# A change to a kernel

A Trainium2 kernel in raw Bass. Each change is traced through the code before it is run; then its result is given, and at the end why.

## The inputs

From the reference program:

~~~python
D_MODEL = 1024
BATCH = 1
SEQ = 2048
DEPTH = 2
GRID_W = 64
CTX_LEN = 256
D_MIX = 1024
FOUR_GROUPS = 4
FOUR_DIM = 64
D_FOUR = FOUR_GROUPS * FOUR_DIM
NA_HEADS = 6
NA_HEAD_DIM = 64
D_NA = NA_HEADS * NA_HEAD_DIM
NA_KH = 8
NA_KW = 16
GLA_HEADS = 4
GLA_DK = 48
GLA_DV = 96
D_GLA_K = GLA_HEADS * GLA_DK
D_GLA_V = GLA_HEADS * GLA_DV
GLA_RANK = 16
GLA_TAU = 16.0
GLA_CHUNK = 64
ROPE_BASE = 10000.0
EPS = 1e-6
IN_SIZES = (D_FOUR, D_FOUR, D_NA, D_NA, D_NA, D_NA, D_GLA_K, D_GLA_K, D_GLA_V, D_GLA_V, GLA_RANK, GLA_RANK)
D_IN = sum(IN_SIZES)
IN_SPLITS = tuple(int(s) for s in np.cumsum(IN_SIZES)[:-1])
_first_inputs = first_inputs
_narrow_inputs = first_inputs
DEPTH_2 = 1
N_HEADS = 8
HEAD_DIM = 64
ATTN_WIDTH = N_HEADS * HEAD_DIM
DILATIONS = ((128, 1), (512, 4), (2048, 16))
BLK = 128
ROPE_THETA = 10000.0
GMLP_GROUPS = 4
GMLP_WIDTH = D_MODEL // 2
GMLP_GROUP_DIM = GMLP_WIDTH // GMLP_GROUPS
CHUNK = 128
IN_COLS = 4 * ATTN_WIDTH + 3 * GMLP_WIDTH
def setup_inputs(seed=0):
    out = dict(first_inputs(seed))
    for name, value in second_inputs(seed + 1).items():
        if name != "x":
            out[name + "_2"] = value
    return out
def setup_inputs(seed=0):
    import zlib
    import numpy as np
    out = dict(_drawn_inputs(seed))
    spreads = {}
    factors = {'ctx': 3.016,
     'q_norm_2': 8.0,
     'k_norm_2': 8.0,
     'ln_v_g_2': 5.587,
     'ln_v_b_2': 6.109,
     'b_spatial_2': 2.918,
     'g_ple_2': 2.861,
     'b_ple_gate_2': 2.991}
    for name, (base, spread) in spreads.items():
        noise = np.random.default_rng([zlib.crc32(name.encode()), seed]).standard_normal(out[name].shape)
        drawn = base * np.exp(spread * noise) if base else spread * noise
        out[name] = __import__('jax').numpy.asarray(drawn.astype(out[name].dtype))
    for name, factor in factors.items():
        out[name] = (out[name] * factor).astype(out[name].dtype)
    return out
~~~

## The kernel

This version passes the check below. Parts that the changes do not touch are left out, as marked.

~~~python
import math
import numpy as np
import concourse.bass as bass
from concourse import mybir
from contextlib import contextmanager
F32 = mybir.dt.float32
F32R = mybir.dt.float32r
I32 = mybir.dt.int32
ALU = mybir.AluOpType
ACT = mybir.ActivationFunctionType
AX = mybir.AxisListType
D = 1024
# ... lines 13 to 19 left out
D_FOUR, D_NA, D_GK, D_GV = 256, 384, 192, 384
NA_H, NA_D = 6, 64
# ... lines 22 to 27 left out
TM = 1024 + D_NA + D_GV
# ... lines 29 to 35 left out
class Phase:
    def __init__(self, nc, name):
        self.nc, self.name = nc, name
    def sb(self, name, shape, dt=F32):
        return self.nc.alloc_sbuf_tensor(f"{self.name}_{name}", list(shape), dt)
    def ps(self, name, shape=(128, 512)):
        return self.nc.alloc_psum_tensor(f"{self.name}_{name}", list(shape), F32)
    def sem(self, name):
        return self.nc.alloc_semaphore(f"{self.name}_{name}")
# ... lines 45 to 60 left out
def ada_phase(nc, l, io, keep):
    with phase(nc, "ada") as P:
# ... lines 63 to 67 left out
        acc = [P.ps(f"acc{n}") for n in range(6)]
        tp = P.ps("tp")
# ... lines 70 to 73 left out
        with nc.Block() as block:
# ... lines 75 to 90 left out
            def _(pe):
# ... lines 92 to 99 left out
                for j in range(2 * KC):
                    last = nc.tensor.transpose(tp[:, 2 * j:2 * j + 2], arow[:, j * 128:(j + 1) * 128],
                                               keep["ident"][0:2, 0:2])
# ... lines 103 to 116 left out
def norm_transpose(P, nc, src, hT, ident, eps, groups, scale_of, shift_of, pre=None, copied=None):
# ... lines 118 to 124 left out
    tp = [P.ps(f"ntp{b}") for b in range(4)]
# ... lines 126 to 136 left out
    with nc.Block() as block:
        @block.sync
        def _(sp):
# ... lines 140 to 143 left out
            for g, n in enumerate(groups):
# ... lines 145 to 164 left out
        def act_evac(act, g):
            n = groups[g]
            for k in range(1, KC, 2):
# ... lines 168 to 172 left out
                act.activation(hT.hi[:, k, 512 * g:512 * g + 128 * n], tm[k % 4][:, 0:128 * n], ACT.Copy).then_inc(hi_ok[1], 1)
        @block.scalar
        def _(act):
            for g, n in enumerate(groups):
# ... lines 177 to 230 left out
        def _(pe):
            for g, n in enumerate(groups):
                pe.wait_ge(xn_ok, g + 1)
                for k in range(KC):
# ... lines 235 to 237 left out
                    for t in range(n):
                        last = nc.tensor.transpose(tp[k % 4][:, t * 128:(t + 1) * 128],
                                                   xb[g % 3][:, t, k * 128:(k + 1) * 128], ident[:, :])
                    last.then_inc(tp_ok, 1)
                nc.tensor.drain().then_inc(x_free, 1)
def project_cm(P, nc, hT, w, dst, n_chunks):
# ... lines 244 to 247 left out
    acc = [P.ps(f"acc{b}") for b in range(len(TT))]
# ... lines 249 to 259 left out
    with nc.Block() as block:
# ... lines 261 to 281 left out
        def _(pe):
            pe.drain().then_inc(mm_ok, 2 * len(TT))
            def body(i, j):
                c = 2 * i + j
                pe.wait_ge(w_ok, c + 2)
                for n, (t0, tn) in enumerate(TT):
# ... lines 288 to 294 left out
        def _(dve):
# ... lines 296 to 304 left out
            def body(i, j):
# ... lines 306 to 309 left out
                for n, (t0, tn) in enumerate(TT):
# ... lines 311 to 315 left out
        def _(act):
            act.drain().then_inc(ev_act, nA)
            def body(i, j):
                c = 2 * i + j
                act.wait_ge(z_out[j], 16 * i + 1)
                for n, (t0, tn) in enumerate(TT):
                    if n % 2:
                        act.wait_ge(mm_ok, len(TT) * (c + 2) + n + 1)
                        act.activation(zo[j][:, t0:t0 + tn], acc[n][:, 0:tn], ACT.Copy).then_inc(ev_act, 1)
            both(act, body)
def project_tm(P, nc, hT, w, dst, widths, funcs, tiles, heads=None):
# ... lines 327 to 330 left out
    acc = [P.ps(f"tacc{b}") for b in range(3)]
# ... lines 332 to 334 left out
    units = {n: u for u, n in enumerate(c * tiles + t for c in range(n_chunks) if funcs[c] is None for t in range(tiles))}
    mm_ok, ev = [P.sem(s) for s in ("tmm_ok", "tev")]
    with nc.Block() as block:
        @block.sync
        def _(sp):
# ... lines 340 to 347 left out
            for c in range(n_chunks):
                if c + 1 < n_chunks:
                    load(c + 1)
                for t in range(tiles):
                    n = c * tiles + t
                    if n in units:
                        heads.finished(sp, units[n])
# ... lines 355 to 375 left out
        def _(dve):
# ... lines 377 to 389 left out
            for c in range(n_chunks):
                for t in range(tiles):
# ... lines 392 to 394 left out
                    if n in units:
                        heads.dve(dve, units[n], acc[n % 3], zo[n % 3], ev, z_out[n % 3], 16 * (n // 3))
        @block.gpsimd
        def _(pool):
# ... lines 399 to 404 left out
            for c in range(n_chunks):
                for t in range(tiles):
# ... lines 407 to 409 left out
                    if n in units:
                        heads.pool(pool, units[n], zo[n % 3], z_out[n % 3], 16 * (n // 3))
        @block.scalar
        def _(act):
            if heads:
                heads.tables_act(act)
            for c in range(n_chunks):
                for t in range(tiles):
                    n = c * tiles + t
                    act.wait_ge(mm_ok, n + 1)
                    if n in units:
                        heads.act(act, units[n], acc[n % 3])
# ... lines 422 to 425 left out
class Neighbourhood:
    def __init__(self, P):
        self.q = P.sb("q", [128, 3, LT])
        self.kk = P.sb("k", [128, 3, LT])
        self.t2 = P.sb("t2", [128, NA_H, 15, GRID])
        self.ti = P.sb("ti", [128, NA_H, 9 * GRID + LC])
# ... lines 432 to 435 left out
    def load(self, eng, l, io):
# ... lines 437 to 442 left out
        for s in range(2):
            for h in range(NA_H):
# ... lines 445 to 458 left out
    def bias(self, nc, dve):
# ... lines 460 to 463 left out
        nc.vector.tensor_tensor(t2[:, :, :, :].rearrange("p h r c -> p (h r) c"), t2[:, :, :, :].rearrange("p h r c -> p (h r) c"),
                                self.cmask[:, None, :].to_broadcast([128, NA_H * 15, GRID]), ALU.add)
# ... lines 466 to 471 left out
def fourier_phase(nc, l, io, keep, na):
    with phase(nc, "four") as P:
# ... lines 474 to 483 left out
        acc = [P.ps(f"acc{b}") for b in range(6)]
        fx_in, w_in, d1_in, d2_in, w2_mm, w2_ok, ab_mm, ab_dve, ab_act, y_mm, y_ev, o_mm, o_ev = [P.sem(s) for s in (
            "fx_in", "w_in", "d1_in", "d2_in", "w2_mm", "w2_ok", "ab_mm", "ab_dve", "ab_act", "y_mm", "y_ev",
            "o_mm", "o_ev")]
# ... lines 488 to 493 left out
        with nc.Block() as block:
# ... lines 495 to 513 left out
            def _(pool):
                na.clear(nc, pool)
                na.scale(nc, pool)
                for n in range(NO):
                    pool.wait_ge(o_ev, n + 1)
                    if n < 16:
                        dst = io["mix"][0:LX, 0:256].rearrange("(a b c) d -> b a c d", a=16, b=16)[n, :, :, :]
                        pool.dma_start(dst, fo[n % 3][:, :]).then_inc(o_out[n % 3], 16)
                    else:
                        pool.dma_start(io["mix"][LX + (n - 16) * 128:LX + (n - 15) * 128, 0:256],
                                       fo[n % 3][:, :]).then_inc(o_out[n % 3], 16)
                for j in range(3):
                    pool.wait_ge(o_out[j], 16 * (NO // 3))
            @block.tensor
            def _(pe):
                pe.wait_ge(w_in, 32)
                for m in range(2):
                    for cs in range(2):
                        for k in range(2):
                            last = nc.tensor.matmul(acc[m][:, cs * 256:(cs + 1) * 256], dch[:, cs, k, m * 128:(m + 1) * 128],
                                                    wf[:, k, :], start=(k == 0), stop=(k == 1))
                last.then_inc(w2_mm, 1)
                pe.wait_ge(w2_ok, 1)
                pe.wait_ge(fx_in, 16)
                for t in range(NAB):
                    if t >= 2:
                        pe.wait_ge(ab_act if t % 2 else ab_dve, t // 2)
                    for k in range(2):
                        lhs = fx[:, k, t:LX:N2] if t < N2 else fx[:, k, LX + (t - N2) * 128:LX + (t - N2 + 1) * 128]
                        last = nc.tensor.matmul(acc[2 + t % 2][:, :], lhs, w2[:, k, :], start=(k == 0), stop=(k == 1))
                    last.then_inc(ab_mm, 1)
                pe.wait_ge(d1_in, 16)
                pe.wait_ge(ab_dve, NAB // 2)
                pe.wait_ge(ab_act, NAB // 2)
                for t in range(N2):
                    if t >= 2:
                        pe.wait_ge(y_ev, t - 1)
                    b = acc[4 + t % 2]
                    nc.tensor.matmul(b[:, 0:256], d1[:, t, 0, :], ab[:, t, 0:256], start=True, stop=False)
                    nc.tensor.matmul(b[:, 0:256], d1[:, t, 2, :], ab[:, t, 256:512], start=False, stop=True)
                    nc.tensor.matmul(b[:, 256:512], d1[:, t, 1, :], ab[:, t, 0:256], start=True, stop=False)
                    nc.tensor.matmul(b[:, 256:512], d1[:, t, 0, :], ab[:, t, 256:512], start=False, stop=True).then_inc(y_mm, 1)
                pe.wait_ge(d2_in, 32)
                for n in range(NO):
                    if n >= 2:
                        pe.wait_ge(o_ev, n - 1)
                    b = acc[n % 2]
                    if n < 16:
                        pe.wait_ge(yi_in[n // 4], 16)
                        nc.tensor.matmul(b[:, 0:256], d2[:, 0, :], ab[:, n, 0:256], start=True, stop=False)
                        last = nc.tensor.matmul(b[:, 0:256], d2[:, 1, :], ab[:, n, 256:512], start=False, stop=True)
                    else:
                        for k in range(2):
                            for cs in range(2):
                                last = nc.tensor.matmul(b[:, 0:256], dc[:, cs, k, (n - 16) * 128:(n - 15) * 128],
                                                        ab[:, N2 + k, cs * 256:(cs + 1) * 256],
                                                        start=(k + cs == 0), stop=(k + cs == 2))
                    last.then_inc(o_mm, 1)
            @block.vector
            def _(dve):
                dve.wait_ge(w2_mm, 1)
                nc.vector.tensor_copy(w2[:, 0, :], acc[0][:, :])
                nc.vector.tensor_copy(w2[:, 1, :], acc[1][:, :]).then_inc(w2_ok, 1)
                for t in range(0, NAB, 2):
                    dve.wait_ge(ab_mm, t + 1)
                    nc.vector.tensor_copy(ab[:, t, :], acc[2][:, :]).then_inc(ab_dve, 1)
                na.bias(nc, dve)
                for n in range(NO):
                    dve.wait_ge(o_mm, n + 1)
                    if n >= 3:
                        dve.wait_ge(o_out[n % 3], 16 * (n // 3))
                    nc.vector.tensor_copy(fo[n % 3][:, :], acc[n % 2][:, 0:256]).then_inc(o_ev, 1)
            @block.scalar
            def _(act):
                for t in range(1, NAB, 2):
                    act.wait_ge(ab_mm, t + 1)
                    act.activation(ab[:, t, :], acc[3][:, :], ACT.Copy).then_inc(ab_act, 1)
                for t in range(N2):
                    act.wait_ge(y_mm, t + 1)
                    if t >= 4:
                        act.wait_ge(y_out[t % 4], 16 * (t // 4))
                    act.activation(yo[t % 4][:, :], acc[4 + t % 2][:, :], ACT.Copy).then_inc(y_ev, 1)
def neighbourhood_phase(nc, l, io, keep, na):
    with phase(nc, "na") as P:
# ... lines 598 to 612 stand in the diff
            w0 = min(max(2 * i - 4, 0), ROWS - KH)
            inner = 2 <= i < ROWS // 2 - 2
            tiles.append((128 * i, w0, 9 if inner else 8, w0 - 2 * i + 7, inner))
        for i in range(LC // 128):
# ... lines 617 to 622 stand in the diff
            out = [(0, j, 128, j * 128, w0 // 2 + j) for j in range(wl // 128)]
            out += [(1, j, 128, wl + j * 128, NX + j) for j in range(2)]
            if wl % 128:
                out.append((1, 2, 64, wl - 64, w0 // 2 + wl // 128))
            return out
        with nc.Block() as block:
            @block.sync
            def _(sp):
                sp.dma_start(v[:, :, :], io["ztm"][:, 1024:1024 + D_NA].rearrange("(t p) c -> p t c", p=128)).then_inc(v_in, 16)
                for i, t in enumerate(tiles):
                    sp.wait_ge(o_ev, i + 1)
                    sp.dma_start(io["mix"][t[0]:t[0] + 128, 256:640], o[i % 2][:, :]).then_inc(o_out[i % 2], 16)
                for j in range(2):
                    sp.wait_ge(o_out[j], 16 * (len(tiles) // 2))
            @block.tensor
            def _(pe):
                def score_pair(p):
                    i, c = units[2 * p][0], units[2 * p][1] // 2
                    tok, w0, nr, _, _ = tiles[i]
                    if p >= 1:
                        pe.wait_ge(m_ok, 2 * p)
                    wl = nr * GRID
                    spans = [(a, min(a + 512, wl), w0 * GRID + a) for a in range(0, wl, 512)] + [(wl, wl + 256, LX)]
                    for a, b, k0 in spans:
                        for h in range(2):
                            last = nc.tensor.matmul(sp_ps[h][:, a:b], q[64 * h:64 * h + 64, c, tok:tok + 128],
                                                    kk[64 * h:64 * h + 64, c, k0:k0 + b - a], start=True, stop=True)
                    last.then_inc(s_mm, 1)
                def transposes(n):
                    i, h = units[n]
                    pe.wait_ge(e_ok, n + 1)
                    ks = key_tiles(i)
                    if n >= 1:
                        pe.wait_ge(ta_ev, n)
                    local = [x for x in ks if x[0] == 0]
                    for _, j, nk, c0, _ in local:
                        last = nc.tensor.transpose(tpa[0:nk, j * 128:(j + 1) * 128], s_sb[n % 3][:, c0:c0 + nk], keep["ident"][:, :])
                    (last if local else pe.drain()).then_inc(ta_mm, 1)
                    if n >= 1:
                        pe.wait_ge(tb_ev, n)
                    for bk, j, nk, c0, _ in ks:
# ... lines 664 to 691 stand in the diff
                    i, h = units[n]
                    _, _, nr, b0, inner = tiles[i]
                    wl = nr * GRID
                    dve.wait_ge(s_mm, n // 2 + 1)
                    if n >= 3:
                        dve.wait_ge(tb_mm, n - 2)
                    ps, ss, m = sp_ps[h % 2], s_sb[n % 3], st[:, i % 2, h, :]
                    if inner:
                        nc.vector.tensor_tensor_reduce(out=ss[:, 0:wl + 256], in0=ps[:, 0:wl + 256], in1=ti[:, h, :], scale=-1.0,
                                                       scalar=HIGHEST, op0=ALU.add, op1=ALU.min, accum_out=m[:, 1:2]).then_inc(m_ok, 1)
                        return
                    if nr:
                        bias = t2[:, h, b0:b0 + nr, :].rearrange("p r c -> p (r c)")
                        nc.vector.tensor_tensor_reduce(out=ss[:, 0:wl], in0=ps[:, 0:wl], in1=bias, scale=-1.0, scalar=HIGHEST,
                                                       op0=ALU.add, op1=ALU.min, accum_out=m[:, 0:1])
                        dve.drain()
                    nc.vector.tensor_scalar(ss[:, wl:wl + 256], ps[:, wl:wl + 256], -1.0, m[:, 0:1] if nr else HIGHEST,
                                            ALU.mult, ALU.min, accum_out=m[:, 1:2]).then_inc(m_ok, 1)
# ... lines 710 to 723 stand in the diff
                    nc.vector.reciprocal(rd[:, i % 2, :], st[:, i % 2, :, 3])
                    dve.drain()
# ... lines 726 to 740 stand in the diff
                    i, h = units[n]
                    w = tiles[i][2] * GRID + 256
                    act.wait_ge(m_ok, n + 1)
                    if h == 0 and i >= 2:
                        act.wait_ge(o_ev, i - 1)
# ... lines 746 to 763 stand in the diff
    order = [fwd, list(range(NCH - 1, LX // CH - 1, -1)) + list(range(LX // CH - 1, -1, -1))]
    TT = [(i * 512, min(512, LT - i * 512)) for i in range((LT + 511) // 512)]
    with phase(nc, "gla") as P:
        perm = P.sb("perm", [128, 128])
        mask = P.sb("mask", [128, 2, 128], I32)
        start = P.sb("start", [128, LT])
        wa = P.sb("wa", [64, 256])
        ba = P.sb("ba", [128, 4])
        z = P.sb("z", [64, LT])
        q = P.sb("q", [128, LT])
        k = P.sb("k", [128, LT])
        v = P.sb("v", [128, NT, 2 * GDV])
        b = [P.sb(f"b{d}", [128, LT]) for d in range(2)]
        t1 = [P.sb(f"t{d}", [128, LT]) for d in range(2)]
        cs, sn = t1[0][:, 0:LX], t1[1][:, 0:LX]
        qd = [P.sb(f"qd{d}", [128, LT]) for d in range(2)]
        kd = [P.sb(f"kd{d}", [128, LT]) for d in range(2)]
        kt = [P.sb(f"kt{d}", [128, NT, 128]) for d in range(2)]
        eb = P.sb("eb", [128, 2, NCH])
        S = P.sb("S", [128, 2, NCH, GDV])
        at = P.sb("at", [128, 2, 2, 128])
        asum = [P.sb(f"asum{j}", [128, 2, 128]) for j in range(2)]
        o = [P.sb(f"o{j}", [128, 2 * GDV]) for j in range(2)]
        bank = [P.ps(f"bank{n}") for n in range(8)]
        turn = lambda d, n: bank[(5 * d + n) % 8]
        ups = [[bank[2 * p + j] for j in range(2)] for p in range(2)]
        aps = [[bank[2 * j + h] for h in range(2)] for j in range(2)]
        ops = [[bank[4 + 2 * j + h] for h in range(2)] for j in range(2)]
        UB = 5
        batches = [range(s0, min(s0 + UB, NCH - 1)) for s0 in range(0, NCH - 1, UB)]
        NB = len(batches)
        names = ("perm_in", "cst_in", "q_in", "k_in", "v_in", "rot_mm", "rot_ev", "qk_ok", "g_mm", "abs_ok", "min_ok", "ln_ok", "b_ok",
                 "exp_q", "exp_k", "end_ok", "exp_e", "qd_ok", "kd_ok", "kte_ok", "kt_mm", "kt_dve", "kt_act", "u_mm", "s_ok",
                 "a_mm", "a_ok", "o_mm", "o_ok")
        m = {n: P.sem(n) for n in names}
        o_out = [P.sem(f"o_out{j}") for j in range(2)]
        KG = (NT + 3) // 4
        KD, KA = (KG + 1) // 2, KG // 2
        def group(g):
            return range(4 * g, min(4 * g + 4, NT))
        def store(sp, g):
            hh, n = g // NT, g % NT
            sp.wait_ge(m["o_ok"], g + 1)
            sp.dma_start(io["mix"][n * 128:(n + 1) * 128, 640 + hh * 192:640 + (hh + 1) * 192],
                         o[g % 2][:, :]).then_inc(o_out[g % 2], 16)
        with nc.Block() as block:
            @block.sync
            def _(sp):
                def load_qk(hh):
                    sp.dma_start(q[:, :], io["zcm"][8 + hh, :, :]).then_inc(m["q_in"], 16)
                    sp.dma_start(cs, io["rope_cs"][:, 0, :]).then_inc(m["k_in"], 16)
                    sp.dma_start(sn, io["rope_cs"][:, 1, :]).then_inc(m["k_in"], 16)
                    sp.dma_start(k[:, :], io["zcm"][10 + hh, :, :]).then_inc(m["k_in"], 16)
                sp.dma_start(perm[:, :], io["rope_perm"]).then_inc(m["perm_in"], 16)
                load_qk(0)
                for dst, src in ((mask[:, :, :], io["gla_mask"]), (start[:, :], io["chunk_start"]),
                                 (wa[:, :], io["w_alpha"][bass.ds(l, 1), :, :].rearrange("a p n -> p (a n)")),
                                 (ba[:, :], io["b_alpha"][bass.ds(l, 1), :, :].rearrange("a p n -> p (a n)")),
                                 (z[0:RANK, :], io["zcm"][8, GDK:64, :]), (z[32:32 + RANK, :], io["zcm"][8, 64 + GDK:128, :])):
                    sp.dma_start(dst, src).then_inc(m["cst_in"], 16)
                for hh in range(2):
                    if hh:
                        sp.wait_ge(m["kt_mm"], 2 * KG)
                        sp.wait_ge(m["kd_ok"], 2)
                        sp.wait_ge(m["qd_ok"], 2)
                        load_qk(1)
                        for n in range(NT):
                            store(sp, n)
                    c0 = 1024 + D_NA + hh * 2 * GDV
                    sp.dma_start(v[:, :, :], io["ztm"][:, c0:c0 + 2 * GDV].rearrange("(t p) c -> p t c", p=128)).then_inc(m["v_in"], 16)
                for n in range(NT, 2 * NT):
                    store(sp, n)
                for j in range(2):
                    sp.wait_ge(o_out[j], 16 * NT)
            @block.tensor
            def _(pe):
                def products(g):
                    n = g % NT
                    if g >= 2:
                        pe.wait_ge(m["a_ok"], g - 1)
# ... lines 844 to 850 left out
                for hh in range(2):
# ... lines 852 to 855 left out
                    for w, src in enumerate((q, k)):
# ... lines 857 to 864 left out
                    for d in range(2):
                        for n, (a, w) in enumerate(TT):
# ... lines 867 to 876 left out
                    for d in range(2):
                        r = 2 * hh + d
                        pe.wait_ge(m["kte_ok"], r + 1)
                        for g in range(KG):
# ... lines 881 to 883 left out
                            for t in group(g):
                                last = nc.tensor.transpose(turn(d, g)[:, (t - 4 * g) * 128:(t - 4 * g + 1) * 128],
                                                           t1[d][:, t * 128:(t + 1) * 128], keep["ident"][:, :])
# ... lines 887 to 889 left out
                    pe.wait_ge(m["v_in"], 16 * (hh + 1))
                    for i, steps in enumerate(batches):
# ... lines 892 to 906 left out
                    for n in range(NT):
# ... lines 908 to 913 left out
                        for h in range(2):
                            oc = ops[g % 2][h][:, 0:GDV]
                            nc.tensor.matmul(oc, asum[g % 2][:, h, :], v[:, n, h * GDV:(h + 1) * GDV],
                                             start=True, stop=False, skip_group_check=True)
                            for cc in range(2):
                                for d in range(2):
                                    c = 2 * n + cc
                                    last = nc.tensor.matmul(ops[g % 2][h][64 * cc:64 * cc + 64, 0:GDV],
                                                            qd[d][64 * h:64 * h + 64, c * 64:(c + 1) * 64],
                                                            S[64 * h:64 * h + 64, d, c, :], start=False, stop=(d == 1),
                                                            skip_group_check=True)
                        last.then_inc(m["o_mm"], 1)
            @block.vector
            def _(dve):
# ... lines 928 to 930 left out
                for hh in range(2):
                    dve.wait_ge(m["q_in"], 16 * (hh + 1))
                    dve.wait_ge(m["k_in"], 48 * (hh + 1))
                    for w, x in enumerate((q, k)):
# ... lines 935 to 944 left out
                    for d in range(2):
                        r = 2 * hh + d
                        dve.wait_ge(m["abs_ok"], r + 1)
                        for n, (a, w) in enumerate(TT):
# ... lines 949 to 975 left out
                    for i, steps in enumerate(batches):
# ... lines 977 to 1006 left out
            def _(act):
                for hh in range(2):
                    for d in range(2):
# ... lines 1010 to 1013 left out
                        for n, (a, w) in enumerate(TT):
# ... lines 1015 to 1030 left out
                    for d in range(2):
                        r = 2 * hh + d
                        for g in range(1, KG, 2):
                            act.wait_ge(m["kt_mm"], KG * r + g + 1)
                            n = len(group(g))
                            act.activation(kt[d][:, 4 * g:4 * g + n, :],
                                           turn(d, g)[:, 0:128 * n].rearrange("p (a b) -> p a b", b=128), ACT.Copy).then_inc(m["kt_act"], 1)
                    for n in range(NT):
# ... lines 1039 to 1042 left out
                        for h in range(2):
                            last = act.activation(o[g % 2][:, h * GDV:(h + 1) * GDV], ops[g % 2][h][:, 0:GDV], ACT.Copy)
                        last.then_inc(m["o_ok"], 1)
def out_phase(nc, l, io, keep):
    with phase(nc, "out") as P:
# ... lines 1048 to 1058 left out
        tp = [[P.ps(f"tp{j}{h}") for h in range(2)] for j in range(2)]
        acc = [[P.ps(f"acc{j}{h}") for h in range(2)] for j in range(2)]
        w_in, ss_ok, sr_ok, m_ok, t_mm, t_dve, t_act, y_mm, y_ok, x_ok = [P.sem(s) for s in (
            "w_in", "ss_ok", "sr_ok", "m_ok", "t_mm", "t_dve", "t_act", "y_mm", "y_ok", "x_ok")]
# ... lines 1063 to 1067 left out
        with nc.Block() as block:
            @block.sync
            def _(sp):
# ... lines 1071 to 1074 left out
                for t in range(NT):
                    rows = slice(t * 128, (t + 1) * 128)
                    if t >= 2:
                        sp.wait_ge(m_ok, t - 1)
# ... lines 1079 to 1098 left out
            def _(dve):
                def mixed(t):
# ... lines 1101 to 1114 left out
                    nc.vector.tensor_tensor(g, g, sq[:, :, :], ALU.mult).then_inc(m_ok, 1)
# ... lines 1116 to 1153 left out
            def _(act):
# ... lines 1155 to 1158 left out
                for k in range(KC):
                    act.wait_ge(raw_in[k], 16)
                    act.activation(w.hi[:, k, :], raw[k][:, :], ACT.Copy).then_inc(w_hi, 1)
                for t in range(NT):
# ... lines 1163 to 1165 left out
                    act.activation(mT[t % 2].hi[:, 4:8, :], tp[t % 2][1][:, :].rearrange("p (a b) -> p a b", b=128), ACT.Copy).then_inc(t_act, 1)
# ... lines 1167 to 1169 left out
            def _(pe):
                def transposes(t):
                    pe.wait_ge(m_ok, t + 1)
                    if t >= 2:
                        pe.wait_ge(t_dve, t - 1)
                    for k in range(KC):
                        last = nc.tensor.transpose(tp[t % 2][k // 4][:, (k % 4) * 128:(k % 4 + 1) * 128],
                                                   mx[t % 2][:, k * 128:(k + 1) * 128], keep["ident"][:, :])
                    last.then_inc(t_mm, 1)
# ... lines 1179 to 1191 left out
class HeadNormRope:
    def __init__(self, P, nc, io, keep):
        self.nc, self.io, self.keep = nc, io, keep
# ... lines 1195 to 1218 left out
    def tables_dve(self, dve):
# ... lines 1220 to 1234 left out
        for w, (turn, add) in enumerate(((0.25, math.pi / 2), (0.0, 0.0))):
# ... lines 1236 to 1320 left out
def branch_phase(nc, io, keep, fw):
    blocks = []
    for br, r in enumerate((1, 4, 16)):
# ... lines 1324 to 1329 left out
    use = {}
    def add(kind, i):
        use[(kind, i)] = len(steps)
# ... lines 1333 to 1341 left out
    for u, (kind, i) in enumerate(steps):
        g = i if kind == "p" else 4 * (i - 1)
        first.setdefault(g, []).append(u)
    with phase(nc, "br") as P:
# ... lines 1346 to 1352 left out
        pt = [P.sb(f"pt{j}", [128, 4, 128]) for j in range(2)]
        nm = P.sb("nm", [128, 2, 2])
        o = [P.sb(f"o{j}", [128, ORW]) for j in range(2)]
        S = [[P.ps(f"S{h}{j}") for j in range(2)] for h in range(2)]
        T = [P.ps(f"T{j}") for j in range(2)]
        O = [P.ps(f"O{j}") for j in range(2)]
        band_in, s_mm, m_ok, n_ok, e_ok, t_mm, pv_mm, o_ev = [P.sem(s) for s in (
            "band_in", "s_mm", "m_ok", "n_ok", "e_ok", "t_mm", "pv_mm", "o_ev")]
# ... lines 1361 to 1372 left out
        with nc.Block() as block:
            @block.sync
            def _(sp):
# ... lines 1376 to 1383 left out
                for n in range(NB):
# ... lines 1385 to 1388 left out
                    sp.wait_ge(o_ev, n + 1)
# ... lines 1390 to 1393 left out
            def _(pe):
                def transposes(u):
                    kind, i = steps[u]
                    if u >= 2:
                        pe.wait_ge(ev[u % 2], u // 2)
                    if kind == "p":
                        pe.wait_ge(e_ok, i + 1)
                        hs = halves(i // 4)
                        for h in range(2):
                            for w in hs:
                                last = nc.tensor.transpose(T[u % 2][:, (2 * h + w) * 128:(2 * h + w + 1) * 128],
                                                           s_sb[i % 2][:, h, w * 128:(w + 1) * 128], keep["ident"][:, :])
                    else:
                        pe.wait_ge(ld[i % 3], 16 * (i // 3 + 1))
                        o0 = 0 if kind == "q" else 512
                        for c in range(4):
                            last = nc.tensor.transpose(T[u % 2][:, c * 128:(c + 1) * 128],
                                                       x[i % 3][:, o0 + c * 128:o0 + (c + 1) * 128], keep["ident"][:, :])
                    last.then_inc(t_mm, 1)
                def scores(g):
# ... lines 1414 to 1417 left out
                    if g >= 2:
                        pe.wait_ge(m_ok, g - 1)
# ... lines 1420 to 1423 left out
                    last.then_inc(s_mm, 1)
                def values(g):
                    n, p = g // 4, g % 4
                    wait_evac(pe, use[("p", g)])
                    if p == 0:
                        pe.wait_ge(v_ok, n + 1)
                    if p == 0 and n >= 2:
                        pe.wait_ge(o_ev, n - 1)
                    hs = halves(n)
                    for h in range(2):
                        for w in hs:
                            last = nc.tensor.matmul(O[n % 2][:, p * 128:(p + 1) * 128], pt[g % 2][:, 2 * h + w, :],
                                                    vp[(n - 1 + w) % 4][:, p, 64 * h:64 * h + 128],
                                                    start=(w == hs[0] and h == 0), stop=(w == 1 and h == 1))
                    last.then_inc(pv_mm, 1)
# ... lines 1439 to 1441 left out
                for g in range(NG + 1):
# ... lines 1443 to 1447 left out
                    if g >= 1:
                        values(g - 1)
            @block.gpsimd
            def _(pool):
# ... lines 1452 to 1455 left out
                for n in range(NB):
                    pool.wait_ge(ld[n % 3], 16 * (n // 3 + 1))
                    if n >= 4:
                        pool.wait_ge(pv_mm, 4 * (n - 2))
# ... lines 1460 to 1463 left out
            def take(eng, copy, u):
# ... lines 1465 to 1467 left out
                if kind == "p":
                    if i >= 2:
                        eng.wait_ge(pv_mm, i - 1)
                    if len(halves(i // 4)) == 2:
                        copy(pt[i % 2][:, :, :], src).then_inc(ev[u % 2], 1)
                    else:
                        copy(pt[i % 2][:, 1::2, :], src[:, 1::2, :]).then_inc(ev[u % 2], 1)
                else:
                    if i >= 2:
                        eng.wait_ge(s_mm, 4 * (i - 1))
                    copy((qT[i % 2] if kind == "q" else kT[i % 3])[:, :, :], src).then_inc(ev[u % 2], 1)
            @block.vector
            def _(dve):
                def maxima(g):
                    n, p = g // 4, g % 4
                    dve.wait_ge(s_mm, g + 1)
# ... lines 1484 to 1492 left out
                    dve.drain().then_inc(m_ok, 1)
                    if g >= 2:
                        dve.wait_ge(e_ok, g - 1)
# ... lines 1496 to 1507 left out
            def _(act):
                def exps(g):
# ... lines 1510 to 1517 left out
                    last.then_inc(e_ok, 1)
                take_ = lambda u: take(act, lambda d, s: act.activation(d, s, ACT.Copy), u)
                take_(1)
                exps(0)
                for g in range(NG + 1):
# ... lines 1523 to 1527 left out
                    if g and g % 4 == 0:
                        n = g // 4 - 1
                        act.wait_ge(pv_mm, 4 * (n + 1))
                        act.activation(o[n % 2][:, 0:512], O[n % 2][:, :], ACT.Copy).then_inc(o_ev, 1)
def last_phase(nc, io, keep, fw):
    with phase(nc, "fin") as P:
# ... lines 1534 to 1557 left out
        accO = [P.ps(f"accO{i}") for i in range(2)]
        accG = [P.ps(f"accG{i}") for i in range(2)]
        accP = [P.ps(f"accP{i}") for i in range(2)]
        TD, TE = P.ps("TD"), P.ps("TE")
# ... lines 1562 to 1575 left out
        with nc.Block() as block:
# ... lines 1577 to 1610 left out
            def _(pe):
# ... lines 1612 to 1616 left out
                def spread(src, key):
                    banks_free(key)
                    for k in range(KC):
                        last = nc.tensor.transpose((TD if k < 4 else TE)[:, (k % 4) * 128:(k % 4 + 1) * 128],
                                                   src[:, k * 128:(k + 1) * 128], keep["ident"][:, :])
# ... lines 1622 to 1625 left out
                for g in range(4):
                    last = nc.tensor.transpose(TD[:, g * 128:(g + 1) * 128], ws[:, g, :], keep["ident"][:, :])
                last.then_inc(m["wsT_mm"], 1)
                for t in range(-2, NX + 1):
# ... lines 1630 to 1661 left out
                    if ok(t + 2):
# ... lines 1663 to 1669 left out
                        for k in range(2):
                            last = nc.tensor.transpose(TE[:, k * 128:(k + 1) * 128], pl[u % 2][:, k * 128:(k + 1) * 128], keep["ident"][:, :])
# ... lines 1672 to 1780 left out
            def _(act):
                for t in range(-2, NX + 1):
# ... lines 1783 to 1791 left out
                    if ok(t + 1):
# ... lines 1793 to 1796 left out
                        act.activation(mT.hi[:, 4:8, :], TE[:, :].rearrange("p (a b) -> p a b", b=128), ACT.Copy)
                        act.activation(mTf[:, :, :], TE[:, :].rearrange("p (a b) -> p a b", b=128), ACT.Copy).then_inc(m["e_ev"], 1)
# ... lines 1799 to 1801 left out
                    if ok(t):
                        act.wait_ge(m["e_mm"], idx[("hn", t)] + 1)
                        for k in range(4, KC):
                            last = act.activation(hT[:, k, :], TE[:, (k - 4) * 128:(k - 3) * 128], ACT.Copy, scale=gp[:, k:k + 1])
                        last.then_inc(m["e_ev"], 1)
                    if ok(t + 2):
# ... lines 1808 to 1813 left out
                        act.activation(plT[u % 4][:, :, :], TE[:, 0:256].rearrange("p (a b) -> p a b", b=128), ACT.Copy).then_inc(m["e_ev"], 1)
def second_block(nc, io, keep):
    with nc.cleanup_on_exit():
# ... lines 1817 to 1825 left out
        with phase(nc, "nt2") as P:
            norm_transpose(P, nc, io["xres"][0:LX, :], hT, keep["ident"], keep["eps"], [4] * 4,
                           lambda k, g: gin[:, k:k + 1], lambda k, g: 0.0, pre=(io["norm_f"], True))
        with phase(nc, "tz") as P:
            order = [2, 0, 1, 3, 4, 5, 6]
            project_tm(P, nc, hT, lambda c: io["w_in2"][order[c], :, :, :],
                       lambda c, t: io["z2"][t * 128:(t + 1) * 128, order[c] * 512:(order[c] + 1) * 512],
                       [512] * 7, [ACT.Copy] + [None] * 2 + [ACT.Silu] * 2 + [ACT.Gelu_apprx_tanh] * 2, NX,
# ... lines 1834 to 1838 left out
def first_layer(nc, l, io, keep):
    ada_phase(nc, l, io, keep)
    with nc.cleanup_on_exit():
        hT = Split(nc.alloc_sbuf_tensor, "hT", [128, KC, LT])
        with phase(nc, "nt") as P:
            norm_transpose(P, nc, io["xres"], hT, keep["ident"], keep["eps"], [4, 4, 4, 4, 2],
# ... lines 1845 to 1849 left out
        with phase(nc, "tm") as P:
            project_tm(P, nc, hT,
                       lambda c: io["w_gate" if c < 2 else "w_val"][bass.ds(l * 2 + c % 2, 1), :, :, :].rearrange("a p k m -> p (a k) m"),
                       lambda c, t: io["ztm"][t * 128:(t + 1) * 128, (c * 512 if c < 2 else 256 + c * 384):(c * 512 + 512 if c < 2 else 640 + c * 384)],
                       [512, 512, 384, 384], [ACT.Silu] * 2 + [ACT.Copy] * 2, NT)
# ... lines 1855 to 1860 left out
def program(nc, io):
    keep = {
        "ident": nc.alloc_sbuf_tensor("ident", [128, 128], F32),
        "eps": nc.alloc_sbuf_tensor("eps", [128, 1], F32),
        "shift": nc.alloc_sbuf_tensor("shift", [128, KC, 2], F32),
        "scale": nc.alloc_sbuf_tensor("scale", [128, KC, 2], F32),
        "copied": nc.alloc_semaphore("copied"),
    }
    with phase(nc, "start") as P:
        ident_in, eps_ok = P.sem("ident_in"), P.sem("eps_ok")
        with nc.Block() as block:
            @block.sync
            def _(sp):
                sp.dma_start(keep["ident"][:, :], io["ident"]).then_inc(ident_in, 16)
# ... lines 1875 to 1884 left out
def laid_out(a):
# ... lines 1886 to 1889 left out
    fx, fg, nq, nk, nv, ng, gq, gk, gv, gg, zf, zb = (w[:, :, at[i]:at[i + 1]] for i in range(12))
# ... lines 1891 to 1896 left out
    cm = np.concatenate([fx, nq, nk, gqz, heads_padded(gk)], -1)
# ... lines 1898 to 1927 left out
def shape_tables():
    f8, f4 = np.float64, np.float32
    t = {"ident": np.eye(128, dtype=f4)}
# ... lines 1931 to 1974 left out
def build(nc, arrays, debug=()):
    io = {n: nc.dram_tensor(f"in_{n}", v.shape, mybir.dt.from_np(v.dtype), kind="ExternalInput").ap()
          for n, v in arrays.items()}
    scratch = {"xres": [LT, D], "gates": [2, D], "zcm": [CM, 128, LT], "ztm": [LT, TM], "mix": [LT, D],
               "four_y": [N1 * N2, 512], "rpb_pad": [NA_H * 15, 64, 128], "z2": [LX, WB], "branch": [3, LX, ORW]}
# ... lines 1980 to 1991 left out
~~~

## The check

Each version is built for the chip and then run in the instruction-level simulator with its race detector on. The run must end, and the outputs must be finite and agree with the reference within bounds. A version can fail by a data race, a semaphore race, a deadlock, NaN or inf, wrong values, a read of memory that it has not written, or a refusal by the build. The simulator fills memory that was never written with NaN and refuses most reads of bytes that still belong to an earlier tile.

## Change 1, to the kernel above

~~~diff
--- before.py
+++ after.py
@@ -598,15 +598,16 @@
         q, kk, t2, ti = na.q, na.kk, na.t2, na.ti
         v = P.sb("v", [128, NT, D_NA])
         s_sb = [P.sb(f"s{j}", [128, 832]) for j in range(3)]
-        pt = [P.sb(f"pt{j}", [128, 7, 128]) for j in range(2)]
+        pt = [P.sb(f"pt{j}", [128, 2, 7, 128]) for j in range(2)]
+        ot = [P.sb(f"ot{j}", [128, 128]) for j in range(2)]
         st = P.sb("st", [128, 2, NA_H, 4])
         rd = P.sb("rd", [128, 2, NA_H])
         o = [P.sb(f"o{j}", [128, D_NA]) for j in range(2)]
         sp_ps = [P.ps(f"sp{j}", (128, 1024)) for j in range(2)]
         tpa, tpb = P.ps("tpa"), P.ps("tpb")
         ops = [P.ps(f"ops{j}") for j in range(2)]
-        (v_in, s_mm, m_ok, e_ok, ta_mm, tb_mm, ta_ev, tb_ev, pv_mm, o_ev) = [P.sem(s) for s in (
-            "v_in", "s_mm", "m_ok", "e_ok", "ta_mm", "tb_mm", "ta_ev", "tb_ev", "pv_mm", "o_ev")]
+        (v_in, s_mm, m_ok, e_ok, ta_mm, tb_mm, ta_ev, tb_ev, pv_mm, ot_ev, back_mm, pz_ok, o_ev) = [P.sem(s) for s in (
+            "v_in", "s_mm", "m_ok", "e_ok", "ta_mm", "tb_mm", "ta_ev", "tb_ev", "pv_mm", "ot_ev", "back_mm", "pz_ok", "o_ev")]
         o_out = [P.sem(f"o_out{j}") for j in range(2)]
         tiles = []
         for i in range(ROWS // 2):
@@ -617,6 +618,8 @@
             tiles.append((LX + 128 * i, 0, 0, 0, False))
         units = [(i, h) for i in range(len(tiles)) for h in range(NA_H)]
         NU = len(units)
+        NP = NU // 2
+        NPT = NA_H // 2
         def key_tiles(i):
             _, w0, nr, _, _ = tiles[i]
             wl = nr * GRID
@@ -664,28 +667,41 @@
                         if bk == 1:
                             last = nc.tensor.transpose(tpb[0:nk, j * 128:(j + 1) * 128], s_sb[n % 3][:, c0:c0 + nk], keep["ident"][:, :])
                     last.then_inc(tb_mm, 1)
-                def values(n):
-                    i, h = units[n]
-                    pe.wait_ge(ta_ev, n + 1)
-                    pe.wait_ge(tb_ev, n + 1)
-                    if h == 0 and i >= 2:
+                def values(p):
+                    i, c = units[2 * p][0], p % NPT
+                    pe.wait_ge(ta_ev, 2 * p + 2)
+                    pe.wait_ge(tb_ev, 2 * p + 2)
+                    if p >= 2:
+                        pe.wait_ge(ot_ev, p - 1)
+                    ks = key_tiles(i)
+                    for m, (bk, j, _, _, vt) in enumerate(ks):
+                        for h in range(2):
+                            last = nc.tensor.matmul(ops[p % 2][64 * h:64 * h + 64, D_NA:D_NA + 128],
+                                                    v[:, vt, (2 * c + h) * 64:(2 * c + h + 1) * 64], pt[p % 2][:, h, 4 * bk + j, :],
+                                                    start=(m == 0), stop=(m == len(ks) - 1), skip_group_check=True)
+                    last.then_inc(pv_mm, 1)
+                def back(p):
+                    i, c = units[2 * p][0], p % NPT
+                    pe.wait_ge(ot_ev, p + 1)
+                    if c == 0 and i >= 2:
                         pe.wait_ge(o_ev, i - 1)
-                    ks = key_tiles(i)
-                    for m, (bk, j, nk, _, vt) in enumerate(ks):
-                        last = nc.tensor.matmul(ops[i % 2][:, h * 64:(h + 1) * 64], pt[n % 2][0:nk, 4 * bk + j, :],
-                                                v[0:nk, vt, h * 64:(h + 1) * 64], start=(m == 0), stop=(m == len(ks) - 1))
-                    last.then_inc(pv_mm, 1)
+                    nc.tensor.transpose(ops[i % 2][:, c * 128:(c + 1) * 128], ot[p % 2][:, :], keep["ident"][:, :]).then_inc(back_mm, 1)
                 pe.wait_ge(na.k_in, 16)
                 score_pair(0)
-                for n in range(NU + 1):
-                    if n % 2 == 0 and n + 2 < NU:
-                        score_pair(n // 2 + 1)
-                    if n < NU:
-                        transposes(n)
-                    if n == 1:
+                for p in range(NP + 2):
+                    if p + 1 < NP:
+                        score_pair(p + 1)
+                    if p < NP:
+                        transposes(2 * p)
+                    if p >= 2:
+                        back(p - 2)
+                    if p == 1:
                         pe.wait_ge(v_in, 16)
-                    if n >= 1:
-                        values(n - 1)
+                        pe.wait_ge(pz_ok, 1)
+                    if 1 <= p <= NP:
+                        values(p - 1)
+                    if p < NP:
+                        transposes(2 * p + 1)
             @block.vector
             def _(dve):
                 def softmax_max(n):
@@ -710,14 +726,14 @@
                 def probs_out(n):
                     i, h = units[n]
                     dve.wait_ge(ta_mm, n + 1)
-                    if n >= 2:
-                        dve.wait_ge(pv_mm, n - 1)
+                    if n >= 4:
+                        dve.wait_ge(pv_mm, n // 2 - 1)
                     if tiles[i][2]:
-                        nc.vector.tensor_copy(pt[n % 2][:, 0:4, :], tpa[:, :].rearrange("p (a b) -> p a b", b=128)).then_inc(ta_ev, 1)
+                        nc.vector.tensor_copy(pt[n // 2 % 2][:, n % 2, 0:4, :], tpa[:, :].rearrange("p (a b) -> p a b", b=128)).then_inc(ta_ev, 1)
                     else:
                         dve.drain().then_inc(ta_ev, 1)
                 def out(i):
-                    dve.wait_ge(pv_mm, NA_H * (i + 1))
+                    dve.wait_ge(back_mm, NPT * (i + 1))
                     dve.wait_ge(e_ok, NA_H * (i + 1))
                     if i >= 2:
                         dve.wait_ge(o_out[i % 2], 16 * (i // 2))
@@ -726,15 +742,18 @@
                     nc.vector.tensor_tensor(o[i % 2][:, :].rearrange("p (h d) -> p h d", d=64),
                                             ops[i % 2][:, 0:D_NA].rearrange("p (h d) -> p h d", d=64),
                                             rd[:, i % 2, :, None].to_broadcast([128, NA_H, 64]), ALU.mult).then_inc(o_ev, 1)
+                for j in range(2):
+                    last = nc.vector.memset(pt[j][64:128, :, 6, :], 0.0)
+                last.then_inc(pz_ok, 1)
                 softmax_max(0)
                 softmax_max(1)
-                for n in range(NU + 1):
+                for n in range(NU + 4):
                     if n + 2 < NU:
                         softmax_max(n + 2)
                     if n < NU:
                         probs_out(n)
-                    if n >= 2 and (n - 1) % NA_H == NA_H - 1:
-                        out((n - 1) // NA_H)
+                    if n >= NA_H and (n - 4) % NA_H == NA_H - 1:
+                        out((n - 4) // NA_H)
             @block.scalar
             def _(act):
                 def exps(n):
@@ -746,18 +765,26 @@
                     m = st[:, i % 2, h, :]
                     act.activation(s_sb[n % 3][:, 0:w], s_sb[n % 3][:, 0:w], ACT.Exp, scale=-1.0, bias=m[:, 1:2],
                                    accum_out=m[:, 3:4]).then_inc(e_ok, 1)
+                def values_out(p):
+                    act.wait_ge(pv_mm, p + 1)
+                    if p >= 2:
+                        act.wait_ge(back_mm, p - 1)
+                    act.activation(ot[p % 2][:, :], ops[p % 2][:, D_NA:D_NA + 128], ACT.Copy).then_inc(ot_ev, 1)
                 exps(0)
                 for n in range(NU):
                     if n + 1 < NU:
                         exps(n + 1)
+                    if n % 2 and n >= 2:
+                        values_out(n // 2 - 1)
                     act.wait_ge(tb_mm, n + 1)
-                    if n >= 2:
-                        act.wait_ge(pv_mm, n - 1)
+                    if n >= 4:
+                        act.wait_ge(pv_mm, n // 2 - 1)
                     ks = key_tiles(units[n][0])
-                    last = act.activation(pt[n % 2][:, 4:6, :], tpb[:, 0:256].rearrange("p (a b) -> p a b", b=128), ACT.Copy)
+                    last = act.activation(pt[n // 2 % 2][:, n % 2, 4:6, :], tpb[:, 0:256].rearrange("p (a b) -> p a b", b=128), ACT.Copy)
                     if ks[-1][2] == 64:
-                        last = act.activation(pt[n % 2][0:64, 6, :], tpb[0:64, 256:384], ACT.Copy)
+                        last = act.activation(pt[n // 2 % 2][0:64, n % 2, 6, :], tpb[0:64, 256:384], ACT.Copy)
                     last.then_inc(tb_ev, 1)
+                values_out(NP - 1)
 def gla_phase(nc, l, io, keep):
     NCC = LC // CH
     fwd = list(range(LX // CH, NCH)) + list(range(LX // CH))
~~~

### Trace

1. The hunks, in order.
- Allocation: `pt` grows to [128, 2, 7, 128] per slot, and `ot` is two [128,128] buffers. Semaphores `ot_ev`, `back_mm` and `pz_ok` are new. `NP = NU // 2` and `NPT = 3`.
- PE: `values(p)` handles a head pair, with v stationary and pt moving, and writes `ops[p % 2]` columns 384:512. `back(p)` transposes `ot` into `ops[i % 2]` columns 0:384. The loop runs per pair.
- DVE: pt indexing changes, a memset covers slot 6, and `out(i)` waits on `back_mm` and runs later.
- ACT: `values_out(p)` copies `ops[p % 2]` columns 384:512 to `ot`. The pt indexing changes here too.

2. Space. Each `pt` buffer adds 3584 bytes per partition, so two add 7168, and `ot` adds 1024. The total cannot be formed with lines left out. The visible large tensors (q, kk, t2, ti, v, s) come to about 137 KiB with LT = 2304, far from the limit. PSUM: `sp_ps` takes four banks, tpa and tpb two, `ops` two. All eight are in use, so the 128 new columns share the `ops` banks. 384+128 = 512 fp32 fits exactly one bank.

3. Operand legality and layout. Stationary v is [128, 64] and moving pt is [128, 128], so the output is [64, 128] at partition 64h, a legal start. Row 64h+d of `ot`, transposed into c*128, becomes column (2c+h)*64+d, the head order `out` expects. Is c right? p = 3i+c, so `p % NPT` is c.

4. Does the full-height slot 6 read NaN? For inner tiles the list has (1, 2, 64, ...), slot 6. ACT writes rows 0:64 and DVE memsets rows 64:128 of both halves of both buffers. PE waits `pz_ok` before its first `values`. v is loaded for all 128 rows, so rows 64:128 contribute 0 times a finite value. Slots 0..5 are written over full height by tpa and tpb whenever listed.

5. Accumulation bits. In `values`, h = 0 writes quadrants 0-1 and h = 1 quadrants 2-3, so the two starts clear separate zero regions, as the Trainium skill's PSUM page describes them. `back` sits between whole groups in PE order, so no group is broken. Clearing bits leaves the data in columns 0:384.

6. Buffer reuse. pt for n = 4 uses buffer 0, last read by values(0). The wait is `pv_mm >= 1`, which matches. ot for p = 2 waits `back_mm >= 1`, which is back(0). values(2) waits `ot_ev >= 1`, the evacuation of values(0). st for tile i+2 is first rewritten at DVE n = 6i+10, after out(i) at n = 6i+9.

7. Deadlock, first trips. PE p=0: score_pair(1), transposes(0), transposes(1). p=1: score_pair(2), transposes(2), values(0) needing ta_ev and tb_ev 2, transposes(3). p=2: back(0) needs ot_ev 1 from ACT n=3, whose values_out(0) needs pv_mm 1, already given in p=1. Middle: out(0) at DVE n=9 needs back_mm 3. back(2) is in PE p=4 and needs ot_ev 3 from ACT n=7, which needs tb_mm 7 and exps(8). All of these come earlier.

8. Last trips. values(NP-1) is at p = NP and back(NP-1) at p = NP+1. ACT's closing values_out(NP-1) supplies ot_ev NP. The last DVE trip, n = NU+3, gives (NU-1)%6 = 5, so the last out runs. There is no cycle.

9. ACT against PE on the shared banks. values_out(p) reads `ops[p % 2]`. Can PE touch that bank meanwhile? The next PE accesses after values(p) are transposes into tpa and tpb, a score pair, then back(p), which waits `ot_ev >= p+1`. That wait closes this pair.

10. DVE against PE on the shared banks. out(0) reads `ops[0]` columns 0:384 and sits after probs_out(9). PE at p=5 runs score_pair(6), transposes(10), back(3) into ops[1], then values(4) into `ops[4 % 2]`, which is ops[0], columns 384:512. Does anything place values(4) after out(0)?
- values(4) waits ta_ev 10, given by probs_out(9), just before out(0).
- tb_ev 10 and ot_ev 3 come from ACT.
- score_pair(6) waits m_ok 12, softmax_max(11), issued at the top of DVE n=9.
- transposes(10) waits e_ok 11, ta_ev 10 and tb_ev 10. exps(10) has h=4 and carries no o_ev wait.
- back(3) has c=0 but i=1, so no o_ev wait. For larger i it waits o_ev i-1, which is the out two tiles back.

None of these includes out(0)'s completion. The reverse order is absent too: out(0) waits only back_mm 3 and e_ok 6. So a DVE read and PE write of the same bank and quadrants are unordered.

11. The same holds for later tiles: out(i) reads ops[i%2] while values(3i+4), of equal parity, writes it, and the wait in back(3i+3) reaches only out(i-1). values_out(3i+4) on ACT also reads that bank with no o_ev wait, so ACT and DVE reads can meet as well. The columns are disjoint (0:384 against 384:512), so bytes never clash. The Trainium skill's PSUM page says collisions go by bank and quadrant, disjoint columns included, and asks for guarding by bank.

12. Does the removed guard matter? The old `values` wrote ops only in tile order, behind `o_ev >= i-1`. The new `values` has only the ot_ev wait; the o_ev wait moved to `back`. That confirms step 10.

13. Weighing. Values, layout, reuse and progress all hold. The one fault is the missing order between `out(i)` and `values(3i+4)` in one PSUM bank, first possible at out(0) with values(4). It is a bank conflict rather than a byte overlap, so the doubt is whether the check counts it on this schedule. The forecast is a race of the bank-conflict kind.

Verdict before the run: it fails with a data race (chance of passing: 40 in 100).

### Result

The version failed with a data race.

~~~text
PsumBankConflict: PSUM bank conflict (core 0): DVE READ(na_ops0) and the earlier PE WRITE(na_ops0) both use PSUM bank 6, partitions 0-31, and nothing orders them: the earlier instruction is PE instruction #3673 and engine DVE is only synchronized with PE instructions through #3657.
Prior Instruction I-4875 :  PE Matmult wait:S[na_ot_ev]>=3 out=[dt.float32@na_ops0_set+384:[[512, 64], [1, 128]]] in=[dt.float32@na_pt0_set:[[1792, 128], [1, 128]], dt.float32@na_v_set+128:[[6912, 128], [1, 64]]] start_tensor_calc=True stop_tensor_calc=False tile_size=(128, 64) tile_position=(0, 0) 
Current Instruction I-7055 : DVE TensorTensor out=[dt.float32@na_o0_set:[[384, 128], [1, 384]]] in=[dt.float32@na_ops0_set:[[512, 128], [1, 384]], dt.float32@na_rd_set:[[12, 128], [1, 6], [0, 64]]] op=AluOpType.mult  update:S[na_o_ev]++1
~~~

## Trying a fix

Step 10 found this fault: the DVE READ of `na_ops0` is `out(0)`, the PE WRITE at +384 is `values(4)`'s first matmul, #3673, while DVE is synchronized only through #3657. A repair must hold every `values(3i+4)` until `out(i)`; waiting in `values` also orders `values_out`.

~~~diff
--- before.py
+++ after.py
@@ -674,4 +674,6 @@
                     if p >= 2:
                         pe.wait_ge(ot_ev, p - 1)
+                    if c == 1 and i >= 1:
+                        pe.wait_ge(o_ev, i)
                     ks = key_tiles(i)
                     for m, (bk, j, _, _, vt) in enumerate(ks):
~~~

For p = 3i+1 the bank p % 2 is the one `out(i-1)` reads, and `o_ev >= i` counts that read; `values_out(p)` follows through `pv_mm`. No cycle appears: `out(0)` needs `back(2)` and `transposes(9)`, both in PE trip 4, before `values(4)` in trip 5, and later tiles shift alike. The remaining risk is a fault the early stop hid, such as wrong values from the half-height accumulation groups. Chance of passing: 87 in 100.

The patched version passed the check.

The run confirms that ordering `values(3i+4)` after `out(i)` removes the conflict and lets all tiles finish; the patched version was not run on a chip. The patch cures the fault and keeps the pairwise products. It gives up the overlap of `out(i)` with `values(3i+4)`. The next PE step, `transposes(6i+11)`, was behind `out(i)` already: it waits `ta_ev` 6i+11, which `probs_out(6i+10)` gives after `out(i)` in DVE order. The word "must" in the try is too strong: making `out(i)` wait for `values(3i+4)` would order that pair too (not run). No other printed place in this phase needs the same mend.

## Why change 1 failed

The deciding rule, order by bank and quadrant rather than by bytes, stands in the Trainium skill's PSUM page. The page measures a TensorE write against a VectorE read at disjoint columns as `PSUM_COLLISION` with wrong reads, so a chip is open to harm when the two overlap (not run). Before the change only tile i+2 wrote that bank again, behind `pe.wait_ge(o_ev, i - 1)`, where the code's `i` is the writing tile.

The trace in hindsight. The forecast was right. Step 10 decided it, and step 12 names the lost guard.

Step 11 is false in part, for i below 16: "so ACT and DVE reads can meet as well". `values_out` itself has no `o_ev` wait, but ACT reaches `values_out(3i+4)` at n = 6i+11, after `exps(6i+12)`, which waits `o_ev` i+1 and so covers `out(i)`. Only at i = 16, n = 107, is there no further `exps`, and that pair was open in the failing version. The patched version closes it: `values(52)` waits `o_ev` 17, and `values_out(52)` follows through `pv_mm`.

Step 2 is false: "about 137 KiB". The listed tensors make 135936 bytes, 132.75 KiB. Its verdict on space rested on left-out lines; the build accepted the version.

The result settles step 13's doubt: disjoint columns count.

To carry over. When a change puts a second product into spare columns of a PSUM bank, check each new access against every other engine's use of the whole bank and quadrant, since a wait that ordered the old user may not cover the new one.
